# A change to a kernel

A Trainium2 kernel in raw Bass. Each change is traced through the code before it is run; then its result is given, and at the end why.

## The inputs

From the reference program:

~~~python
D_MODEL = 1024
BATCH = 1
SEQ = 256
DEPTH = 1
GRID_W = 64
CTX_LEN = 256
D_MIX = D_MODEL
D_FOURIER = D_MIX // 4
FOURIER_GROUPS = 4
D_FG = D_FOURIER // FOURIER_GROUPS
HEAD_DIM = 64
NA_HEADS = (D_MIX // 2) // HEAD_DIM
D_NA = NA_HEADS * HEAD_DIM
D_CONV = D_MIX - D_FOURIER - D_NA
CONV_WIDTH = 3
D_IN_PROJ = D_FOURIER + 3 * D_NA + 3 * D_CONV
NA_KH = 8
NA_KW = 16
NA_QB = 16
NA_KB = 32
N_GROUPS = 4
EXPERTS_PER_GROUP = 8
N_EXPERTS = N_GROUPS * EXPERTS_PER_GROUP
TOP_K = 2
D_EXPERT = 512
EPS = 1e-6
NEG_INF = -1e30
DEPTH_2 = 4
N_HEADS = D_MODEL // HEAD_DIM
SWA_KV_HEADS = max(1, N_HEADS // 8)
N_MIXERS = 3
SB_BLOCK = 128
MOBA_BLOCK = 256
MOBA_TOPK = 3
MOBA_QCHUNK = 16
SWA_WINDOW = 128
ROPE_THETA = 10000.0
D_FF = -(-8 * D_MODEL // (3 * 256)) * 256
_drawn_inputs = setup_inputs
def setup_inputs(seed=0):
    out = dict(first_inputs(seed))
    for name, value in second_inputs(seed + 1).items():
        if name != "x":
            out[name + "_2"] = value
    return out
def setup_inputs(seed=0):
    import zlib
    import numpy as np
    out = dict(_drawn_inputs(seed))
    spreads = {}
    factors = {'norm2': 2.68,
     'rpb': 8.0,
     'b_rg': 8.0,
     'b_re': 5.396,
     'norm_gain_2': 4.065,
     'moba_qk_gain_2': 8.0,
     'swa_qk_gain_2': 8.0,
     'swa_sinks_2': 200.0}
    for name, (base, spread) in spreads.items():
        noise = np.random.default_rng([zlib.crc32(name.encode()), seed]).standard_normal(out[name].shape)
        drawn = base * np.exp(spread * noise) if base else spread * noise
        out[name] = __import__('jax').numpy.asarray(drawn.astype(out[name].dtype))
    for name, factor in factors.items():
        out[name] = (out[name] * factor).astype(out[name].dtype)
    return out
~~~

## The kernel

This version passes the check below. Parts that the changes do not touch are left out, as marked.

~~~python
from contextlib import ExitStack
import numpy as np
import concourse.bass as bass
from concourse import mybir
F32 = mybir.dt.float32
F32R = mybir.dt.float32r
ALU = mybir.AluOpType
ACT = mybir.ActivationFunctionType
AX = mybir.AxisListType
P = 128
D = 1024
KT = D // P
T = 256
TT = T // P
HD = 64
# ... lines 16 to 21 left out
PAIRS = D // (2 * HD)
# ... lines 23 to 27 left out
FT = DFF // P
GU = FT // 2
MODS = 6 * KT
RING = 3
SLOT = 4096
TRI = 3 * P
LAYERS = 4
CAP = 32
PACK = 2
KINDS = ("sb", "moba", "swa", "sb")
# ... lines 38 to 63 left out
FIRST = {}
_at = 0
for _name, _n, _ in PHASES:
    FIRST[_name] = _at
    _at += _n
def build(nc, ins, out):
    layers = range(LAYERS)
    ctx = ExitStack()
    with ctx:
# ... lines 73 to 85 left out
        xT = sb("xT", [P, KT, T])
        xsq = sb("xsq", [P, KT, T])
        xn = sb("xn", [P, KT, T])
        hT = sb("hT", [P, KT, T])
# ... lines 90 to 115 left out
        bank = [ctx.enter_context(nc.psum_tensor(f"bank{i}", [P, 512], F32)) for i in range(8)]
        def cst(name, lo=0, n=None):
            a, b = CONST[name]
            return const[:, a + lo:(a + lo + n) if n else b]
        def vc(name, lo=0, n=None):
# ... lines 121 to 135 left out
        flat = lambda t: t[:, :, :].rearrange("p k t -> p (k t)")
# ... lines 137 to 147 left out
        parts = (0, 7, 14, 18, FT)
# ... lines 149 to 160 left out
        full = split_views(ring, xsq, xn, hT, mixT, work, qk, qn, qr, vv)
        part = split_views([as_parts(f"ring{s}", [P, SLOT]) for s in range(RING)],
# ... lines 163 to 166 left out
        def tiles_at(name, n, at=0):
# ... lines 168 to 172 left out
        part["xsq"], part["hT"], part["hid"] = tiles_at("xsq", KT), tiles_at("hT", KT), tiles_at("work", FT)
        part["hid_hi"] = [tiles_at(n, 2) for n in ("qk", "qn", "qr")] + [tiles_at(n, KT)[:, 2 * c:2 * c + 2, :] for n in ("xn", "hT") for c in range(4)]
        mix_hi, mix_lo = tiles_at("work", KT, 2 * KT * T), tiles_at("mixT", KT)
# ... lines 176 to 181 stand in the diff
        gained_hi, gained_lo = tiles_at("work", KT), tiles_at("work", KT, KT * T)
        piece_hi = [w_out_hi[1], w_out_hi[0], nc.alloc_sbuf_tensor_at("piece_hi2", [P, KT, P], F32R, offset=offset["qn"])[:, :, :]]
        piece_hi = [b.rearrange("p k n -> p (k n)") for b in piece_hi]
        vv_all = flat(xn).rearrange("p (t d) -> p t d", t=TT)
        htok = flat(xn).rearrange("p (t d) -> p t d", t=TT)
# ... lines 187 to 202 left out
        used = [sem(f"used{s}") for s in range(RING)]
# ... lines 204 to 210 left out
        ada_used, ada_taken, mods_taken = sem("ada_used"), sem("ada_taken"), sem("mods_taken")
# ... lines 212 to 216 left out
        y_done, x_done = sem("y_done"), sem("x_done")
# ... lines 218 to 222 left out
        sk = {n: sem("sb_" + n) for n in (
            "qk_ready", "v_ready", "scores", "zm_ready", "spread", "ln", "sp_ready", "sp_high", "sp_low", "suffix",
            "w_ready", "a_ready", "o_done", "o_ready")}
        sf = {n: sem("sf_" + n) for n in (
            "qk_proj", "squared", "ssum", "ln", "rinv", "qn_ready", "rope", "rot", "qr_ready", "v_ready", "scores",
            "s_ready", "mx", "m_ready", "sink_in", "e_ready", "rs", "p_ready", "t_done", "pt_act", "pt_dve",
            "o_done", "o_ready")}
# ... lines 230 to 238 left out
        attn_hi, attn_lo, o_low, piece_used = (sem(n) for n in ("attn_hi", "attn_lo", "o_low", "piece_used"))
        w_hi, w_lo, h_hi, h_lo, f_hi, f_lo, tile_done = (
            sem(n) for n in ("w_hi", "w_lo", "h_hi", "h_lo", "f_hi", "f_lo", "tile_done"))
        ffn_silu, ffn_hid, gu_sum, half_added = sem("ffn_silu"), sem("ffn_hid"), sem("gu_sum"), sem("half_added")
        stored = sem("stored")
# ... lines 244 to 246 left out
        def split_count(i, step, down=False):
            return (GU + KT) * i + (GU if down else 0) + step
# ... lines 249 to 252 left out
        def steps(eng, lo, hi, body):
            rounds = (hi - lo) // RING
            if rounds >= 2:
                with eng.Fori(0, rounds) as r:
                    for s in range(RING):
                        body(lo + s, r)
            else:
                rounds = 0
            for step in range(lo + RING * rounds, hi):
                body(step, 0)
# ... lines 263 to 268 left out
        def halves_copied(i, step, f):
            return (4 * GU - 1) * i + 4 * step + f
        def gu_hi(step, f):
# ... lines 272 to 277 stand in the diff
            with eng.If(fits == 1):
# ... lines 279 to 310 left out
        GROUP = 3
# ... lines 312 to 319 left out
        def paired(i):
            return PAIRED + i
# ... lines 322 to 326 left out
        DOTTED, DOTS = 9, 24
# ... lines 328 to 354 left out
        def out_splits(layer):
            return piece_splits(layer) + PIECES * (KINDS[layer] in SPLIT)
        def split_norms(layer, ffn):
            return 2 * KT + 6 + KT * (2 * layer + split_before(layer + ffn))
# ... lines 359 to 372 left out
        x_parts, ctx_parts = (part["xsq"], part["hT"]), (ctx_tiles[:, 1, :, :], ctx_tiles[:, 0, :, :])
# ... lines 374 to 386 left out
        def _(sp):
# ... lines 388 to 394 left out
            for name, count, width in PHASES:
# ... lines 396 to 441 left out
                elif name == "v_0":
                    for c, m in enumerate((6, 7)):
                        load(c, 0)
                        sp.wait_ge(ada_used, ada_place(m) - 2)
                        sp.dma_start(ada_buffer(m), ins["ada2"][m]).then_inc(side_landed[m - 6], 16)
                else:
                    steps(sp, 0, count, load)
# ... lines 449 to 457 stand in the diff
            pool.wait_ge(rest_loaded, 16)
# ... lines 459 to 503 left out
        def _(pe):
# ... lines 505 to 538 left out
            def split_product(dst, w, x, start, stop, shared=False):
                for a, b in ((0, 0), (0, 1), (1, 0)):
                    m = mm(dst, w[a], x[b], start=start and (a, b) == (0, 0), stop=stop and a == 1, skip_group_check=shared)
                return m
# ... lines 543 to 545 left out
            def high_product(dst, w, x, start):
                mm(dst[:, :], w, both(*x), start=start, stop=False)
            def low_product(dst, w, x, stop):
                return mm(dst[:, 0:T], w, x[0], start=False, stop=stop)
            def chunk3(n, cols):
                return slot(n)[:, 0:KT * cols].rearrange("p (k n) -> p k n", k=KT)
            def spread_row():
                pe.wait_ge(pool_made, 3)
                pe.wait_ge(x_done, KT * 2 + 4)
# ... lines 555 to 585 stand in the diff
                c = d // 4
# ... lines 587 to 589 left out
                for step in range(k0, k1):
                    k = MIX_ORDER[step]
                    if d % 4 == 0 and step % 2 == 0:
                        pe.wait_ge(attn_lo, 3 * NA_PAIRS + 4 * c + step // 2 + 1)
# ... lines 594 to 630 left out
            def group_rows(g, place, lo=0, hi=GROUP):
                for c, m in enumerate(chunks_of(g)):
                    if not lo <= c < hi:
                        continue
                    if m in SUMMED:
                        sum_rows(m, group_bank(place, c))
                        continue
                    wait_ada(pe, m)
                    four_tiles(group_bank(place, c), c2_wide, ada_buffer(m).rearrange("p (k n) -> p k n", k=KT)).then_inc(
                        spare_used if m == SPARE else ada_used, 1)
# ... lines 641 to 678 left out
            def pair_project(dst, x, j, tokens, ready=None):
                pe.wait_ge(attn_lo, 3 * j + x + 1)
                lo = w_pair_lo[x].rearrange("p (k n) -> p k n", k=KT)
# ... lines 682 to 846 left out
            def expert(e, h, p):
                pe.wait_ge(comb_sel, e + 1)
                mm(bank[3][:, 0:T], cst("ones")[0:E, :], comb_e[:, 0:T], start=True, stop=True).then_inc(comb_bc, 1)
                w_gu = [expert_chunk(c, h, p).rearrange("p (k n) -> p k n", k=4) for c in range(2)]
# ... lines 851 to 878 left out
            def rest():
                norm_twice()
                for i in layers:
# ... lines 882 to 888 left out
                    def sb_values(c):
                        for kk in range(4):
                            p = 4 * c + kk
                            hi = piece_hi[p % 3].rearrange("p (k n) -> p k n", k=2)
                            lo = part["w_piece"](piece_chunk(i, p), kk).rearrange("p (k n) -> p k n", k=2)
                            pe.wait_ge(attn_lo, piece_splits(i) + p + 1)
# ... lines 895 to 905 stand in the diff
                            p = V_PIECES + 2 * j + f
                            hi = piece_hi[p % 3].rearrange("p (k n) -> p k n", k=KT)
                            lo = part["w_piece"](piece_chunk(i, p), p % 4).rearrange("p (k n) -> p k n", k=KT)
                            pe.wait_ge(attn_lo, piece_splits(i) + p + 1)
                            for k in range(KT):
                                m = split_product(bank[0][:, f * T:(f + 1) * T], (hi[:, k, :], lo[:, k, :]),
                                                  (part["xsq"][:, k, :], part["hT"][:, k, :]), k == 0, k == KT - 1)
                            m.then_inc(piece_used if p % 4 < 3 else used[piece_chunk(i, p) % RING], 1)
                    def sb_output(j):
# ... lines 915 to 944 left out
                    def sb():
                        for c in range(2):
                            sb_values(c)
                        for j in range(PAIRS):
# ... lines 949 to 954 left out
                            if i == 0 and j == 1:
                                pe.wait_ge(ada_taken, 2)
                            if j >= 1:
                                sb_suffix(j - 1)
                            if j == 0:
                                if i == 0:
                                    group_rows(1, "attn", 1)
# ... lines 962 to 968 stand in the diff
                        lo = part["w_piece"](piece_chunk(i, p), p % 4).rearrange("p (k n) -> p k n", k=KT)
                        pe.wait_ge(attn_lo, piece_splits(i) + p + 1)
                        if f == 0 and g > 0:
                            pe.wait_ge(sf["qn_ready"], 4 * (g - 1) + 2 * x + 2)
                        elif f == 0 and x == 1:
                            pe.wait_ge(sk["v_ready"], 4 * split_before(i) + 2)
# ... lines 975 to 995 left out
                    def moba_turn(j):
                        pe.wait_ge(sf["p_ready"], j + 1)
                        for h in range(2):
                            c = j % 2 * 2 + h
                            for at in range(0, TRI, P):
                                m = nc.tensor.transpose(bank[4 + c][:, at:at + P], prob_l[:, c, at:at + P], cst("ident"))
                        m.then_inc(sf["t_done"], 1)
                    def moba_output(j):
                        pe.wait_ge(sf["pt_act"], j + 1)
                        if j > 0:
                            pe.wait_ge(o_low, PAIRS * i + j)
                        for kt in range(TT):
                            (a, b), (c, d) = tri(kt)
                            for h in range(2):
                                m = mm(bank[3][64 * h:64 * h + 64, a:b], vv_all[:, kt, P * j + 64 * h:P * j + 64 * h + 64], probT_l[:, h, c:d],
                                       start=kt == 0, stop=kt == TT - 1, skip_group_check=True)
                        m.then_inc(sf["o_done"], 1)
                    def moba():
# ... lines 1014 to 1017 left out
                        for g in range(FOURS):
# ... lines 1019 to 1028 left out
                            if g > 0:
                                moba_output(2 * g - 2)
                                moba_turn(2 * g - 1)
                            if g < FOURS - 1:
                                moba_project(g + 1, 0, 1)
# ... lines 1034 to 1044 stand in the diff
                        w = chunk3(n, 3 * P)
                        project(bank[0][:, 0:T], w, 0, hT, x0)
                        project(bank[0][:, T:2 * T], w, P, hT).then_inc(sw["k_proj"], 1)
                        rows(bank[1][:, 0:T].rearrange("p (t n) -> p t n", t=TT), w, 2 * P, P, hT).then_inc(used[n % RING], 1)
                        pe.wait_ge(sw["squared"], 1)
                        mm(bank[2][:, :], cst("headones"), xsq[:, 0:2, :], start=True, stop=True).then_inc(sf["ssum"], 1)
# ... lines 1051 to 1078 left out
                    def swa_values(j):
                        pe.wait_ge(sf["pt_act"], base + j + 1)
                        pe.wait_ge(sf["pt_dve"], j + 1)
                        if j > 0:
                            pe.wait_ge(o_low, PAIRS * i + j)
                        for kt in range(TT):
                            (a, b), (c, d) = tri(kt)
                            for h in range(2):
                                m = mm(bank[3][64 * h:64 * h + 64, a:b], vv[:, kt, 64 * group(j):64 * group(j) + 64], probT_l[:, h, c:d],
                                       start=kt == 0, stop=kt == TT - 1, skip_group_check=True)
                        m.then_inc(sf["o_done"], 1)
                    def swa():
# ... lines 1091 to 1097 left out
                        pe.wait_ge(sw["k_ready"], 1)
# ... lines 1099 to 1106 stand in the diff
                                swa_query(j, KT // 2, KT)
# ... lines 1108 to 1128 stand in the diff
                        for f in range(4):
                            pe.wait_ge(gu_sum, 4 * (GU * i + step - 1) + f + 1)
                            pe.wait_ge(w_hi, 4 * split_count(i, step) + f + 1)
                            for k in range(KT):
                                high_product(bank[f], gu_hi(step, f)[:, k, :], (part["xsq"][:, k, :], part["hT"][:, k, :]), k == 0)
                            pe.wait_ge(w_lo, 4 * split_count(i, step) + f + 1)
# ... lines 1135 to 1167 left out
                    def down(step, r):
                        n = n1 + step
                        if step >= RING - 1:
                            pe.wait_ge(x_done, KT * (3 + 2 * i) + step - (RING - 1) + RING * r)
                        b = bank[5 + step % RING]
# ... lines 1173 to 1188 stand in the diff
                                    m = low_product(b, lo, x, k == FT - 1)
                                else:
                                    m = split_product(b[:, 0:T], (hi, lo), x, k == 0, k == FT - 1)
                            m.then_inc(tile_done if f < 3 else used[n % RING], 1)
# ... lines 1193 to 1196 left out
        def _(act):
            A = nc.scalar.activation
            def copy(o, i):
                return nc.scalar.copy(o, i)
# ... lines 1201 to 1270 left out
            def cast_out(c, p):
                if c == 1:
                    wait_chunk(act, FIRST["out_0"] + 1)
                elif p == 2:
                    wait_chunk(act, FIRST["out_0"])
                elif p == 1:
                    act.wait_ge(na["k_landed"], 16 * (NA_PAIRS + 1))
                else:
                    act.wait_ge(na["q_landed"], 16 * (NA_PAIRS + 2))
                copy(out_hi[c][p], full["w_piece"](FIRST["out_0"] + c, p)).then_inc(attn_hi, 1)
# ... lines 1281 to 1426 left out
            for i in layers:
# ... lines 1428 to 1435 left out
                def cast_out(c, f):
                    n = FIRST[f"out_{i + 1}"] + c
                    if f == 0:
                        wait_chunk(act, n)
                    copy(w_out_hi[f], full["w_gu"](n, f)).then_inc(attn_hi, 1)
                def sb():
# ... lines 1442 to 1447 left out
                    def exponent(j):
                        act.wait_ge(sk["w_ready"], base + j + 1)
                        A(probT_l[:, :, 0:TRI], prob_l[:, 2:4, 0:TRI], ACT.Exp).then_inc(sk["a_ready"], 1)
                    def mixed(j):
                        act.wait_ge(sk["o_done"], base + j + 1)
                        copy(mix_hi[:, j, :], bank[3][:, 0:T]).then_inc(sk["o_ready"], 1)
# ... lines 1454 to 1459 stand in the diff
                            act.wait_ge(sk["zm_ready"], base + j)
                            if j >= 2:
                                act.wait_ge(sk["suffix"], base + j - 1)
                            A(lne, zm[(j - 1) % 2], ACT.Abs).then_inc(sk["spread"], 1)
                            act.wait_ge(sk["spread"], 2 * (base + j) - 1)
                            A(lne, lne, ACT.Exp, scale=-1.0).then_inc(sk["spread"], 1)
                            act.wait_ge(sk["spread"], 2 * (base + j))
                            A(lne, lne, ACT.Ln, bias=1.0).then_inc(sk["ln"], 1)
                        if j >= 2:
                            exponent(j - 2)
                        if j >= 1:
                            act.wait_ge(sk["sp_ready"], base + j)
                            copy(sp_hi, soft_l[:, 2:4, :]).then_inc(sk["sp_high"], 1)
# ... lines 1473 to 1476 left out
                        if j < PAIRS:
                            wait_piece_used(act, i, V_PIECES + 2 * j + 1)
# ... lines 1479 to 1485 stand in the diff
                    mixed(PAIRS - 1)
                    cast_out(0, 2)
                    cast_out(0, 3)
# ... lines 1489 to 1505 left out
                def moba_taken(j):
                    act.wait_ge(sf["t_done"], j + 1)
                    for h in range(2):
                        m = copy(probT_l[:, h, 0:TRI], bank[4 + j % 2 * 2 + h][:, 0:TRI])
                    m.then_inc(sf["pt_act"], 1)
# ... lines 1511 to 1513 left out
                def moba():
# ... lines 1515 to 1518 left out
                    for g in range(FOURS):
# ... lines 1520 to 1538 left out
                        if g > 0:
# ... lines 1540 to 1552 stand in the diff
                def swa_inverse(n, cols, dst_ln, dst):
# ... lines 1554 to 1572 left out
                def swa():
                    act.wait_ge(sw["k_proj"], 1)
                    copy(k_raw, bank[0][:, :])
                    A(xsq[:, 0:2, :], pair_of(bank[0]), ACT.Square).then_inc(sw["squared"], 1)
                    swa_inverse(1, pair_of(bank[2]), xn[:, 0:2, :], xn[:, 2:4, :])
# ... lines 1578 to 1590 stand in the diff
                            act.wait_ge(sf["t_done"], base + j - 1)
# ... lines 1592 to 1602 left out
                else:
                    moba()
                group_out(paired(i), "pairs")
                n0 = FIRST[f"gu_{i}"]
# ... lines 1607 to 1617 stand in the diff
                        wait_used(act, n0 - 1)
                    elif f < 3:
                        act.wait_ge(tile_done, 3 * split_count(i, step - 1, down) + f + 1 + 3 * RING * r)
                    else:
# ... lines 1622 to 1628 stand in the diff
                    else:
                        wait_used(act, n0 + step)
                    copy(gu_sums(step, f), bank[f][:, T:2 * T]).then_inc(half_copied, 1)
                def silu(step):
                    act.wait_ge(gu_sum, 4 * (GU * i + step) + 2)
                    if step == 0:
                        wait_used(act, n0)
                        A(gact[0][:, 0, :], gu_sums(0, 0), ACT.Silu, bias=gate_shift)
                        A(gact[0][:, 1, :], gu_sums(0, 1), ACT.Silu).then_inc(ffn_silu, 1)
                    else:
                        A(gact[step % RING][:, :, :], gact[step % RING][:, :, :], ACT.Silu).then_inc(ffn_silu, 1)
# ... lines 1640 to 1693 left out
                for step in range(1, GU):
                    gate_up(step)
# ... lines 1696 to 1718 stand in the diff
                        split(step, r, f, True)
                steps(act, 1, KT, down)
        @block.vector
        def _(dve):
            V = nc.vector
            count = {}
# ... lines 1725 to 1744 left out
                    V.scalar_tensor_tensor(part["hT"][:, k, :], xn[:, k, :], mod[:, shift + k:shift + k + 1], part["xsq"][:, k, :].bitcast(F32),
                                           ALU.add, ALU.subtract).then_inc(h_lo, 1)
# ... lines 1747 to 1751 left out
            def update(c, f, n, a, g):
# ... lines 1753 to 1764 left out
            def add_squares(e, k0, k1):
                for k in range(k0, k1):
                    dve.wait_ge(sq_ready, tiles_before(e) + k + 1)
                    if k > 1:
                        dve.wait_ge(sq_added, (KT - 2) * (e - 5) + k - 1)
                    V.tensor_tensor(xsq[:, 0, :], xsq[:, 0, :], xsq[:, k, :], ALU.add).then_inc(sq_added, 1)
# ... lines 1771 to 1819 left out
            def low_out(c, step):
                p = OUT_PIECES[step]
                dve.wait_ge(attn_hi, 3 * NA_PAIRS + 4 * c + step + 1)
                V.tensor_tensor(part["w_piece"](FIRST["out_0"] + c, p), full["w_piece"](FIRST["out_0"] + c, p), out_hi[c][p].bitcast(F32),
                                ALU.subtract).then_inc(attn_lo, 1)
# ... lines 1825 to 1851 left out
                    V.tensor_reduce(stat[:, 0, :], soft[:, :, :], AX.X, ALU.max).then_inc(na["step"], 1)
# ... lines 1853 to 1902 left out
            def take_mods(g):
                chunks = chunks_of(g)
                i, lo, n = chunks[0] // 12, 4 * (chunks[0] % 12), 4 * len(chunks)
# ... lines 1906 to 1916 left out
            def dots(i, d0, d1):
                mod = mods(i)
                for d in range(d0, d1):
                    m, q = 12 * i + d // 4, d % 4
                    if q == 0:
                        wait_ada(dve, m)
                    w = ada_buffer(m)[:, q * D:(q + 1) * D]
                    r = V.tensor_tensor_reduce(w, w, c2_row[:, :], 1.0, 0.0, ALU.mult, ALU.add, mod[:, d:d + 1])
                    if q == 3:
                        r.then_inc(ada_used, 1)
# ... lines 1927 to 2059 left out
            for i in layers:
# ... lines 2061 to 2065 left out
                def low_out(c, f):
                    n = FIRST[f"out_{i + 1}"] + c
                    dve.wait_ge(attn_hi, out_splits(i) + 4 * c + f + 1)
                    V.tensor_tensor(part["w_gu"](n, f), full["w_gu"](n, f), w_out_hi[f][:, :, :].bitcast(F32),
                                    ALU.subtract).then_inc(attn_lo, 1)
# ... lines 2071 to 2155 left out
                def moba_scale(j):
                    r = j % 2
                    dve.wait_ge(sf["e_ready"], j + 1)
                    V.reciprocal(stat[:, 4 * r + 3, :], stat[:, 4 * r + 2, :]).then_inc(sf["rs"], 1)
                    dve.wait_ge(sf["rs"], j + 1)
                    for q, (a, b) in enumerate(((0, P), (P, TRI))):
                        m = V.tensor_tensor(prob_l[:, 2 * r:2 * r + 2, a:b], prob_l[:, 2 * r:2 * r + 2, a:b],
                                            stat[:, 4 * r + 3, q:4:2].unsqueeze(2).broadcast_to([P, 2, b - a]), ALU.mult)
                    m.then_inc(sf["p_ready"], 1)
                def moba():
# ... lines 2166 to 2192 left out
                            low_piece(i, at + 8)
# ... lines 2194 to 2201 stand in the diff
                    low_out(0, 2)
                    low_out(0, 3)
# ... lines 2204 to 2238 left out
                def swa():
# ... lines 2240 to 2256 left out
                    swa_normed(0)
# ... lines 2258 to 2267 stand in the diff
                            swa_maxima(j - 1)
# ... lines 2269 to 2281 left out
                else:
                    moba()
                def gained_low(k):
                    dve.wait_ge(h_hi, split_norms(i, True) + k + 1)
# ... lines 2286 to 2296 stand in the diff
                    dve.wait_ge(half_copied, halves_copied(i, step, f))
                    V.tensor_tensor(gu_sums(step, f), bank[f][:, 0:T], gu_sums(step, f), ALU.add).then_inc(gu_sum, 1)
                def product(step):
                    dve.wait_ge(ffn_silu, GU * i + step + 1)
                    dve.wait_ge(gu_sum, 4 * (GU * i + step + 1))
# ... lines 2302 to 2311 left out
                def scale_gate():
                    dve.wait_ge(tile_done, 3 * split_count(i, 0) + 1)
                    V.tensor_reduce(gate_shift, bank[0][:, 0:2], AX.X, ALU.add)
                    V.tensor_tensor(gact[2][:, 0, :], bank[5][:, 0:T], rinv[:, :], ALU.mult).then_inc(gu_sum, 1)
                n_out, e = FIRST[f"out_{i + 1}"], 5 + 2 * i
                for f in range(4):
                    update(0, f, n_out, 1 + i, 2)
# ... lines 2319 to 2364 stand in the diff
                    if d < KT - 1:
                        V.scalar_tensor_tensor(xT[:, d, :], bank[5 + d % RING][:, T:2 * T], mod[:, 5 * KT + d:5 * KT + d + 1], xT[:, d, :],
                                               ALU.mult, ALU.add).then_inc(half_added, 1)
                        dve.wait_ge(half_added, (4 + KT - 1) * i + 4 + d + 1)
                    V.scalar_tensor_tensor(xT[:, d, :], bank[5 + d % RING][:, 0:T], mod[:, 5 * KT + d:5 * KT + d + 1], xT[:, d, :],
                                           ALU.mult, ALU.add).then_inc(x_done, 1)
                def down(step, r):
                    for f in range(4):
                        if f == 2:
                            gated(step - 1)
                        split(step, r, f, True)
# ... lines 2376 to 2389 left out
def constants():
# ... lines 2391 to 2396 left out
    half, d = HD // 2, i % HD
    rot = np.zeros((P, P))
    lo = i[d < half]
# ... lines 2400 to 2409 left out
    sb = [k < q, k + P < q[:, P:]]
# ... lines 2411 to 2440 left out
def lay_out(a):
# ... lines 2442 to 2478 left out
    swa = f["swa_w_in_2"][0]
    for i, kind in enumerate(KINDS):
# ... lines 2481 to 2484 left out
        else:
            w = f["moba_w_in_2"][0] if kind == "moba" else f["sb_w_in_2"][i // 3]
            half = np.arange(P) // (HD // 2) * HD + np.arange(P) % (HD // 2)
            tiles = [[at + P * j + np.arange(P) for j in (2 * c, 2 * c + 1) for at in (0, D)] if kind == "sb" else
                     [at + 2 * P * c + x + half for at in (0, D) for x in (0, HD // 2)] for c in range(PAIRS // 2)]
# ... lines 2490 to 2510 left out
~~~

## The check

Each version is built for the chip and then run in the instruction-level simulator with its race detector on. The run must end, and the outputs must be finite and agree with the reference within bounds. A version can fail by a data race, a semaphore race, a deadlock, NaN or inf, wrong values, a read of memory that it has not written, or a refusal by the build. The simulator fills memory that was never written with NaN and refuses most reads of bytes that still belong to an earlier tile. The race detector takes semaphore waits and drains, with what follows from them, as order. Queue order serves between TensorE's matmuls and transposes, except in the row-tile case below; on another engine it does not order a compute instruction's write after an earlier compute instruction's read, whatever the distance. It also counts as data races, when nothing orders them, two engines on one PSUM bank and 32-partition quadrant, reads included; two matmuls from different row tiles of one tiling mode into one bank and quadrant; and two Pool instructions in which different Q7 cores both read or both write the same 16 partitions, the cores being counted from each operand's start partition. A wait on an engine's compute instruction covers its earlier compute instructions. Most reads of SBUF or PSUM bytes last written under another tensor's name are refused, padding included.

## Change 1, to the kernel above

~~~diff
--- before.py
+++ after.py
@@ -176,6 +176,7 @@
         w_out_hi = [nc.alloc_sbuf_tensor_at("w_out_hi0", [P, KT, P], F32R, offset=offset["const_sb"] + 4 * CONST["dft"][0]),
                     nc.alloc_sbuf_tensor_at("w_out_hi1", [P, KT, P], F32R, offset=offset["gact0"])]
         w_out_hi = [t[:, :, :] for t in w_out_hi] + part["whi"][0:2]
+        first_down_hi = flat(w_out_hi[0])[:, 0:P * parts[1]]
         first_gu_hi = [nc.alloc_sbuf_tensor_at(f"first_gu_hi{f}", [P, KT, P], F32R, offset=offset[n])[:, :, :] for f, n in enumerate(("qk", "qr"))]
         second_gu_hi = [nc.alloc_sbuf_tensor_at(f"second_gu_hi{f}", [P, KT, P], F32R, offset=offset["work"] + 4 * (2 * KT * T + f * KT * P))[:, :, :]
                         for f in range(2)]
@@ -272,6 +273,11 @@
             if step == 0:
                 return first_gu_hi[f] if f < 2 else w_out_hi[f - 2]
             return second_gu_hi[f] if step == 1 and f < 2 else part["whi"][f]
+        def down_hi(step, f):
+            return first_down_hi if (step, f) == (0, 0) else part["whd"][f]
+        DOWN_ORDER = (0, 2, 3, 1)
+        def down_split(i, step, f):
+            return 4 * split_count(i, step, True) + (DOWN_ORDER.index(f) if step == 0 else f) + 1
         def moe_branches(eng, expert, packed, before=None, last=None, rest=None):
             eng.wait_ge(win_ready, 1)
             fits = eng.value_load(win[0:1, 0:1], min_val=0, max_val=1)
@@ -449,9 +455,11 @@
                 if name == "mix":
                     for dst, src, landed_in in behind:
                         sp.dma_start(dst, src).then_inc(landed_in, 16)
+            sp.wait_ge(x_done, KT * (2 + 2 * LAYERS) - 1)
+            sp.dma_start(out[:, 0:KT - 1, :], xT[:, 0:KT - 1, :]).then_inc(stored, 16)
             sp.wait_ge(x_done, KT * (2 + 2 * LAYERS))
-            sp.dma_start(out, xT[:, :, :]).then_inc(stored, 16)
-            sp.wait_ge(stored, 16)
+            sp.dma_start(out[:, KT - 1:KT, :], xT[:, KT - 1:KT, :]).then_inc(stored, 16)
+            sp.wait_ge(stored, 32)
         @block.gpsimd
         def _(pool):
             pool.wait_ge(bias_loaded, 16)
@@ -555,31 +563,37 @@
                 for c in range(2):
                     m = mm(bank[6 + c][:, :], cst("ones"), c2_spread[:, 512 * c:512 * (c + 1)], start=True, stop=True)
                 m.then_inc(row_made, 1)
-            def out_proj(i, last_output=None):
-                for c in range(2):
-                    n = FIRST[f"out_{i + 1}"] + c
-                    for f in range(4):
-                        if (c, f) == (1, 0):
-                            pe.wait_ge(ada_taken, paired(i) + 1)
-                        x = [(mix_hi[:, k, :], mix_lo[:, k, :]) for k in range(KT)]
-                        hi_k, lo_k = ([t[:, k, :] for k in range(KT)] for t in (w_out_hi[f], part["w_gu"](n, f)))
-                        if c == 0:
-                            pe.wait_ge(attn_hi, out_splits(i) + f + 1)
-                            for k in range(KT):
-                                if (f, k) == (0, KT - 1):
-                                    if last_output:
-                                        last_output()
-                                    pe.wait_ge(o_low, PAIRS * (i + 1))
-                                high_product(bank[4 + f], hi_k[k], x[k], k == 0)
-                        pe.wait_ge(attn_lo, out_splits(i) + 4 * c + f + 1)
-                        for k in range(KT):
-                            if c == 0:
-                                m = low_product(bank[4 + f], lo_k[k], x[k], k == KT - 1)
-                            else:
-                                m = split_product(bank[f][:, 0:T], (hi_k[k], lo_k[k]), x[k], k == 0, k == KT - 1)
-                        m.then_inc(y_done if f < 3 else used[n % RING], 1)
-                        if (i, c, f) == (0, 1, 1):
-                            spread_row()
+            def out_high(i, f, k0, k1):
+                pe.wait_ge(attn_hi, out_splits(i) + f + 1)
+                for k in range(k0, k1):
+                    pe.wait_ge(o_low, PAIRS * i + k + 1)
+                    high_product(bank[4 + f], w_out_hi[f][:, k, :], (mix_hi[:, k, :], mix_lo[:, k, :]), k == 0)
+            def out_low(i, f, k0, k1):
+                n = FIRST[f"out_{i + 1}"]
+                pe.wait_ge(attn_lo, out_splits(i) + f + 1)
+                for k in range(k0, k1):
+                    m = low_product(bank[4 + f], part["w_gu"](n, f)[:, k, :], (mix_hi[:, k, :], mix_lo[:, k, :]), k == KT - 1)
+                if k1 == KT:
+                    m.then_inc(y_done if f < 3 else used[n % RING], 1)
+            def out_proj(i):
+                out_high(i, 1, 0, KT - 1)
+                out_high(i, 0, KT - 1, KT)
+                out_low(i, 0, KT - 1, KT)
+                out_high(i, 1, KT - 1, KT)
+                out_low(i, 1, 0, KT)
+                for f in range(2, 4):
+                    out_high(i, f, 0, KT)
+                    out_low(i, f, 0, KT)
+                n = FIRST[f"out_{i + 1}"] + 1
+                pe.wait_ge(ada_taken, paired(i) + 1)
+                for f in range(4):
+                    pe.wait_ge(attn_lo, out_splits(i) + 4 + f + 1)
+                    for k in range(KT):
+                        m = split_product(bank[f][:, 0:T], (w_out_hi[f][:, k, :], part["w_gu"](n, f)[:, k, :]), (mix_hi[:, k, :], mix_lo[:, k, :]),
+                                          k == 0, k == KT - 1)
+                    m.then_inc(y_done if f < 3 else used[n % RING], 1)
+                    if (i, f) == (0, 1):
+                        spread_row()
             MIX_TILES = ((0, 0), (0, T), (2, 0), (2, T), (1, 0), (1, T), (6, 0), (7, 0))
             MIX_ORDER = (0, 1, 2, 3, 6, 7, 4, 5)
             def mix_out(d, k0, k1):
@@ -895,11 +909,15 @@
                             for k in range(2):
                                 at = 2 * kk + k
                                 if c == 0:
+                                    pe.wait_ge(h_hi, split_norms(i, False) + at + 1)
+                                for t in range(TT):
+                                    for w in (hi, lo):
+                                        mm(bank[(1, 4)[c] + t][:, :], part["xsq"][:, at, t * P:(t + 1) * P], w[:, k, :],
+                                           start=at == 0 and w is hi, stop=False)
+                                if c == 0:
                                     pe.wait_ge(h_lo, split_norms(i, False) + at + 1)
                                 for t in range(TT):
-                                    m = split_product(bank[(1, 4)[c] + t][:, :],
-                                                      tuple(part[x][:, at, t * P:(t + 1) * P] for x in ("xsq", "hT")),
-                                                      (hi[:, k, :], lo[:, k, :]), at == 0, at == KT - 1)
+                                    m = mm(bank[(1, 4)[c] + t][:, :], part["hT"][:, at, t * P:(t + 1) * P], hi[:, k, :], start=False, stop=at == KT - 1)
                             m.then_inc(piece_used if kk < 3 else used[piece_chunk(i, p) % RING], 1)
                     def sb_queries(j):
                         for f in range(2):
@@ -962,7 +980,12 @@
                         pe.wait_ge(ada_taken, paired(i))
                         group_rows(paired(i), "pairs")
                         sb_output(PAIRS - 2)
+                        pe.wait_ge(sk["zm_ready"], base + PAIRS)
+                        out_high(i, 0, 0, 3)
                         sb_suffix(PAIRS - 1)
+                        out_high(i, 0, 3, KT - 1)
+                        out_low(i, 0, 0, KT - 1)
+                        sb_output(PAIRS - 1)
                     def moba_project(g, x, f):
                         p = V_PIECES + 4 * g + 2 * x + f
                         hi = piece_hi[p % 3].rearrange("p (k n) -> p k n", k=KT)
@@ -1034,11 +1057,14 @@
                             if g > 0:
                                 moba_output(2 * g - 1)
                             moba_scores(g)
-                        group_rows(paired(i), "pairs", 0, 2)
+                        group_rows(paired(i), "pairs")
                         moba_turn(PAIRS - 2)
-                        group_rows(paired(i), "pairs", 2)
+                        moba_turn(PAIRS - 1)
                         moba_output(PAIRS - 2)
-                        moba_turn(PAIRS - 1)
+                        out_high(i, 0, 0, 4)
+                        moba_output(PAIRS - 1)
+                        out_high(i, 0, 4, KT - 1)
+                        out_low(i, 0, 0, KT - 1)
                     def swa_keys():
                         n = FIRST["kv"]
                         wait_chunk(pe, n)
@@ -1099,8 +1125,12 @@
                         for j in range(1, PAIRS + 2):
                             if j < PAIRS:
                                 swa_query(j, 0, KT // 2)
+                            if j == PAIRS:
+                                group_rows(paired(i), "pairs", 0, 1)
                             if j <= PAIRS:
                                 swa_rotate(j - 1)
+                            if j == PAIRS + 1:
+                                group_rows(paired(i), "pairs", 1)
                             if j >= 3:
                                 swa_values(j - 3)
                             if j < PAIRS:
@@ -1108,21 +1138,22 @@
                             if j <= PAIRS:
                                 swa_scores(j - 1)
                             if j == PAIRS + 1:
-                                group_rows(paired(i), "pairs", 1)
+                                pe.wait_ge(sf["s_ready"], base + PAIRS)
+                                out_high(i, 0, 0, KT - 2)
                             if j >= 2:
                                 swa_turn(j - 2)
-                            if j == PAIRS:
-                                group_rows(paired(i), "pairs", 0, 1)
                             if j < PAIRS:
                                 swa_square_sum(j)
+                        out_high(i, 0, KT - 2, KT - 1)
+                        out_low(i, 0, 0, KT - 1)
+                        swa_values(PAIRS - 1)
                     if KINDS[i] == "swa":
                         swa()
                     elif KINDS[i] == "sb":
                         sb()
                     else:
                         moba()
-                    pe.wait_ge(o_low, PAIRS * (i + 1) - 1)
-                    out_proj(i, {"sb": lambda: sb_output(PAIRS - 1), "swa": lambda: swa_values(PAIRS - 1), "moba": lambda: moba_output(PAIRS - 1)}[KINDS[i]])
+                    out_proj(i)
                     n0 = FIRST[f"gu_{i}"]
                     def gate_up(step):
                         n = n0 + step
@@ -1173,16 +1204,16 @@
                         for f in range(4):
                             def operands(k):
                                 at = (k - parts[f]) * P
-                                return (part["whd"][f][:, at:at + P], part["w_down"](n, f)[:, at:at + P],
+                                return (down_hi(step, f)[:, at:at + P], part["w_down"](n, f)[:, at:at + P],
                                         (part["hid_hi"][k // 2][:, k % 2, :], part["hid"][:, k, :]))
                             if step < KT - 1:
-                                pe.wait_ge(w_hi, 4 * split_count(i, step, True) + f + 1 + 4 * RING * r)
+                                pe.wait_ge(w_hi, down_split(i, step, f) + 4 * RING * r)
                                 for k in range(parts[f], parts[f + 1]):
                                     if step == 0:
                                         pe.wait_ge(f_lo, GU * i + k // 2 + 1)
                                     hi, lo, x = operands(k)
                                     high_product(b, hi, x, k == 0)
-                            pe.wait_ge(w_lo, 4 * split_count(i, step, True) + f + 1 + 4 * RING * r)
+                            pe.wait_ge(w_lo, down_split(i, step, f) + 4 * RING * r)
                             for k in range(parts[f], parts[f + 1]):
                                 hi, lo, x = operands(k)
                                 if step < KT - 1:
@@ -1454,6 +1485,8 @@
                     for j in range(PAIRS + 1):
                         if j >= 3:
                             mixed(j - 3)
+                        if j == PAIRS:
+                            cast_out(0, 0)
                         if j < PAIRS - 1:
                             cast_piece(i, V_PIECES + 2 * (j + 1))
                         if j >= 1:
@@ -1479,7 +1512,6 @@
                             copy(qk[:, :], bank[0][:, :]).then_inc(sk["qk_ready"], 1)
                         if i == 0 and j == PAIRS - 2:
                             group_out(2, "step")
-                    cast_out(0, 0)
                     mixed(PAIRS - 2)
                     cast_out(0, 1)
                     exponent(PAIRS - 1)
@@ -1540,13 +1572,13 @@
                             moba_high(2 * g - 1)
                         if g < FOURS - 2:
                             cast_piece(i, at + 8)
+                    cast_out(0, 0)
+                    cast_out(0, 1)
                     moba_exp(PAIRS - 2)
-                    cast_out(0, 0)
                     moba_exp(PAIRS - 1)
                     moba_taken(PAIRS - 2)
-                    cast_out(0, 1)
+                    moba_taken(PAIRS - 1)
                     moba_high(PAIRS - 2)
-                    moba_taken(PAIRS - 1)
                     moba_high(PAIRS - 1)
                     cast_out(0, 2)
                     cast_out(0, 3)
@@ -1578,13 +1610,11 @@
                     swa_raw(0)
                     swa_inverse(2, bank[2][:, 0:T], xn[:, 0, :], xn[:, 2, :])
                     for j in range(1, PAIRS + 3):
-                        if j == PAIRS + 1:
-                            cast_out(0, 0)
                         if j >= 3:
                             act.wait_ge(sf["o_done"], base + j - 2)
                             copy(mix_hi[:, j - 3, :], bank[3][:, 0:T]).then_inc(sf["o_ready"], 1)
-                        if j == PAIRS + 1:
-                            cast_out(0, 1)
+                        if j in (PAIRS, PAIRS + 1):
+                            cast_out(0, j - PAIRS)
                         if j < PAIRS:
                             swa_raw(j)
                         if 2 <= j < PAIRS + 2:
@@ -1607,11 +1637,11 @@
                 n1 = FIRST[f"down_{i}"]
                 def split(step, r, f, down=False):
                     n = (n1 if down else n0) + step
-                    if down and step == 0 and f < 2:
-                        if f == 0:
-                            act.wait_ge(tile_done, 3 * split_count(i, GU))
-                        else:
+                    if down and step == 0:
+                        if f == 1:
                             wait_used(act, n - 1)
+                    elif down and step == 1 and f == 0:
+                        act.wait_ge(tile_done, 3 * split_count(i, GU))
                     elif not down and step == 0:
                         act.wait_ge(y_done, 3 + 6 * i + (f + 2 if f > 1 else 1))
                     elif not down and step == 1:
@@ -1622,7 +1652,7 @@
                         wait_used(act, n - 1, r)
                     if not down and step == 2 and f < 2:
                         act.wait_ge(h_lo, split_norms(i, True) + 2 * KT)
-                    copy(part["whd"][f] if down else gu_hi(step, f), (full["w_down"] if down else full["w_gu"])(n, f)).then_inc(w_hi, 1)
+                    copy(down_hi(step, f) if down else gu_hi(step, f), (full["w_down"] if down else full["w_gu"])(n, f)).then_inc(w_hi, 1)
                 def half(step, f):
                     if f < 3:
                         act.wait_ge(tile_done, 3 * split_count(i, step) + f + 1)
@@ -1696,23 +1726,25 @@
                 def hidden(p):
                     act.wait_ge(ffn_hid, GU * i + p + 1)
                     copy(part["hid_hi"][p], hid[:, 2 * p:2 * p + 2, :]).then_inc(f_hi, 1)
-                for p in range(3):
-                    half(GU - 1, p)
-                    if p == 2:
-                        silu(GU - 1)
-                    hidden(p)
+                half(GU - 1, 0)
+                hidden(0)
                 wait_chunk(act, n1)
                 split(0, 0, 0, True)
-                half(GU - 1, 3)
+                for p in range(1, 4):
+                    hidden(p)
+                half(GU - 1, 1)
+                for p in range(4, 7):
+                    hidden(p)
+                split(0, 0, 2, True)
+                half(GU - 1, 2)
+                silu(GU - 1)
+                split(0, 0, 3, True)
                 if i + 1 in layers:
                     log_exp_tables()
-                for p in range(3, GU):
+                split(0, 0, 1, True)
+                half(GU - 1, 3)
+                for p in range(7, GU):
                     hidden(p)
-                    if p == 4:
-                        split(0, 0, 1, True)
-                    if p == 6:
-                        for f in range(2, 4):
-                            split(0, 0, f, True)
                 def down(step, r):
                     wait_chunk(act, n1 + step, r)
                     for f in range(4):
@@ -2194,8 +2226,8 @@
                     moba_maxima(PAIRS - 2)
                     moba_maxima(PAIRS - 1)
                     moba_scale(PAIRS - 2)
+                    moba_scale(PAIRS - 1)
                     low_out(0, 0)
-                    moba_scale(PAIRS - 1)
                     low_mix(sf, PAIRS - 1, PAIRS - 2)
                     low_out(0, 1)
                     low_mix(sf, PAIRS, PAIRS - 1)
@@ -2258,10 +2290,10 @@
                     for j in range(1, PAIRS + 2):
                         if j <= PAIRS:
                             swa_turned(j - 1)
+                        if j == PAIRS + 1:
+                            low_out(0, 0)
                         if j >= 2:
                             swa_scale(j - 2)
-                        if j == PAIRS + 1:
-                            low_out(0, 0)
                         if j >= 3:
                             low_mix(sf, base + j - 2, j - 3)
                         if j <= PAIRS:
@@ -2286,11 +2318,12 @@
                     V.scalar_tensor_tensor(gained_lo[:, k, :], xT[:, k, :], gain[:, 2, k:k + 1], gained_hi[:, k, :].bitcast(F32),
                                            ALU.mult, ALU.subtract).then_inc(h_lo, 1)
                 def split(step, r, f, down=False):
-                    dve.wait_ge(w_hi, 4 * split_count(i, step, down) + f + 1 + 4 * RING * r)
                     n = FIRST[f"down_{i}" if down else f"gu_{i}"] + step
                     if down:
-                        m = V.tensor_tensor(part["w_down"](n, f), full["w_down"](n, f), part["whd"][f].bitcast(F32), ALU.subtract)
+                        dve.wait_ge(w_hi, down_split(i, step, f) + 4 * RING * r)
+                        m = V.tensor_tensor(part["w_down"](n, f), full["w_down"](n, f), down_hi(step, f).bitcast(F32), ALU.subtract)
                     else:
+                        dve.wait_ge(w_hi, 4 * split_count(i, step) + f + 1 + 4 * RING * r)
                         m = V.tensor_tensor(part["w_gu"](n, f), full["w_gu"](n, f), gu_hi(step, f).bitcast(F32), ALU.subtract)
                     m.then_inc(w_lo, 1)
                 def add_half(step, f):
@@ -2319,46 +2352,53 @@
                     low_out(1, f)
                     if f == 1:
                         split(0, 0, 0)
-                    if f == 3:
-                        split(0, 0, 1)
                 take_mods(paired(i))
+                split(0, 0, 1)
                 dve.wait_ge(h_hi, split_norms(i, True) + 1)
                 V.tensor_tensor(shift_parts[:, :, 1], mods(i)[:, 3 * KT:4 * KT], shift_parts[:, :, 0].bitcast(F32), ALU.subtract)
                 for k in range(4):
                     gained_low(k)
                 add_squares(e, 1, 4)
-                for f in range(4):
+                update(1, 0, n_out + 1, 1 + i, 2)
+                split(0, 0, 2)
+                add_squares(e, 4, 5)
+                gained_low(4)
+                for f in range(1, 3):
                     update(1, f, n_out + 1, 1 + i, 2)
-                    if f < 2:
-                        split(0, 0, f + 2)
-                    if f < 3:
-                        add_squares(e, f + 4, f + 5)
-                    gained_low(f + 4)
+                add_squares(e, 5, 6)
+                gained_low(5)
+                update(1, 3, n_out + 1, 1 + i, 2)
+                add_squares(e, 6, 7)
+                gained_low(6)
+                split(0, 0, 3)
+                gained_low(7)
                 if i == 0:
                     dve.wait_ge(row_made, 1)
                 normalise_split(e, split_norms(i, True) + KT, 2, mods(i), 3 * KT)
                 scale_gate()
                 for step in range(1, GU):
                     gate_up(step)
-                    if i + 1 in layers:
-                        dots(i + 1, DOTS * (step - 1) // (GU - 1), DOTS * step // (GU - 1))
+                    if i + 1 in layers and step < GU - 1:
+                        dots(i + 1, DOTS * (step - 1) // (GU - 2), DOTS * step // (GU - 2))
                 def hidden(p):
                     dve.wait_ge(f_hi, GU * i + p + 1)
                     two = slice(2 * p, 2 * p + 2)
                     V.tensor_tensor(part["hid"][:, two, :], hid[:, two, :], part["hid_hi"][p].bitcast(F32), ALU.subtract).then_inc(f_lo, 1)
-                for p in range(3):
-                    add_half(GU - 1, p)
+                add_half(GU - 1, 0)
+                hidden(0)
+                split(0, 0, 0, True)
+                for p in range(1, 4):
                     hidden(p)
+                add_half(GU - 1, 1)
+                for p in range(4, 7):
+                    hidden(p)
+                add_half(GU - 1, 2)
+                for f in DOWN_ORDER[1:]:
+                    split(0, 0, f, True)
                 add_half(GU - 1, 3)
-                split(0, 0, 0, True)
                 product(GU - 1)
-                for p in range(3, GU):
+                for p in range(7, GU):
                     hidden(p)
-                    if p == 4:
-                        split(0, 0, 1, True)
-                    if p == 6:
-                        for f in range(2, 4):
-                            split(0, 0, f, True)
                 def gated(d):
                     mod = mods(i)
                     wait_used(dve, FIRST[f"down_{i}"] + d)
~~~

### Trace

1. Hunks in order.
- `first_down_hi` is a 896-column view of `w_out_hi[0]`.
- `down_hi`, `DOWN_ORDER` and `down_split` are new.
- SP stores `out` in two DMAs, with `stored` reaching 32.
- PE `out_proj` becomes `out_high`/`out_low` plus a loop (banks 4 to 7 for c=0, 0 to 3 for c=1; semaphores `attn_hi`, `attn_lo`, `o_low`, `y_done`, `used`).
- `sb_values` reorders its three products and adds an `h_hi` wait.
- The tails of `sb`, `moba` and `swa` on PE hold parts of `out_high(i, 0, ..)` and `out_low(i, 0, ..)`.
- PE `down` uses `down_hi` and `down_split`.
- ACT moves `cast_out` and the moba tail calls, changes the waits of `split`, and reorders the hidden phase.
- DVE moves `low_out`, `moba_scale`, the gate/up splits, the updates, the dots and the hidden phase.

2. View sizes. D_FF is -(-8192 // 768) * 256 = 2816, so FT = 22, GU = 11 and `parts` = (0, 7, 14, 18, 22). `P * parts[1]` = 896 fits the 1024 columns of `flat(w_out_hi[0])`. `operands(k)` for f=0 reaches at = 768 and ends at 896. The dtype stays F32R. Closed.

3. Store. Columns 0 to 6 wait for `x_done` at KT*(2+2*LAYERS)-1 and column 7 for the full count. `x_done` is incremented by DVE once per update in d order, so one less than the total covers tiles 0 to 6. The two DMAs touch disjoint bytes, and the last wait is 32 = 2*16. Closed.

4. Does `out_proj` still accumulate each bank from start to stop? For f=0 in sb the high parts are 0..3, 3..7, then 7..8 in `out_proj`; low parts are 0..7 and 7..8, with stop at k = 7. Moba has 0..4, 4..7; swa has 0..6, 6..7; both finish in `out_proj`. `k == 0` starts once, and `m.then_inc` occurs only for `k1 == KT`, once per f. `high_product` writes all 512 columns with `both(*x)` and the low part adds to columns 0:T. The order of `y_done` increments stays f=0, 1, 2. Closed on counts.

5. Could bank 4 still be in use when `out_high(i, 0, ..)` starts it? In sb the added wait is `zm_ready` at base + PAIRS, a DVE or ACT step after the last scores. In swa it is `sf["s_ready"]` at base + PAIRS. In moba it follows `moba_turn(PAIRS - 1)`, which writes banks 6 and 7, and `moba_output(PAIRS - 2)`, which waits for `pt_act` at PAIRS - 1, the copy out of banks 4 and 5. `out_high` for f=2 in bank 6 comes after `moba_output(PAIRS - 1)`, which waits for the last copy. Some consumers are left out, so full proof is not available; the printed waits point the right way.

6. Order in moba: PE issues both turns, needing `p_ready` = PAIRS; DVE now runs `moba_scale(PAIRS - 1)` before `low_out(0, 0)`, and ACT has cast both `cast_out(0, 0)` and `cast_out(0, 1)` before the exponentials. No wait cycle appears in the printed lines: `moba_exp` depends on maxima that precede `moba_scale` on DVE. Closed.

7. First down step, with new order. ACT casts f = 0, 2, 3, 1; DVE splits 0, then `DOWN_ORDER[1:]`, the same order. `down_split(i, 0, f)` gives base + 1, 4, 2, 3 for f = 0, 1, 2, 3, matching the increments of `w_hi` and `w_lo`. For step > 0 it gives f + 1. Counts agree.

8. Is `first_down_hi` free at its write? `w_out_hi[0]` is also `gu_hi(0, 2)`. ACT's `half(GU - 1, 0)` waits for a `tile_done` of step 10, and PE finished step 0 before. Closed. Whether `whd[2]`, `whd[3]` overlap `whi` depends on views in left-out lines; the halves 1 and 2 issued before them imply tiles 0 to 1 and 0 to 2 are done.

9. Now the wait for `whd[0]` in the later steps. The printed chain is `if down and step == 0`, then `elif down and step == 1 and f == 0: act.wait_ge(tile_done, 3 * split_count(i, GU))`, and further on `elif f < 3:` with `3 * split_count(i, step - 1, down) + f + 1 + 3 * RING * r`. The caller is `steps(act, 1, KT, down)`. There `rounds = (8 - 1) // 3 = 2`, so `eng.Fori(0, 2)` runs with bodies traced for step = 1, 2, 3, and step = 7 follows with r = 0.

10. The Python test `step == 1` is decided once while the body is traced, and serves both r = 0 and r = 1. Round 0 is real step 1: `whd[0]` was not used by step 0 (that was `first_down_hi`), so waiting for all gate/up tiles is enough. Round 1 is real step 4. The replaced wait had asked for `3 * split_count(i, 0, True) + 1 + 9`, which for i = 0 is 33 + 10 = 43: tile 0 of real step 3. The new wait asks for 33 without any r term, and is already met.

11. Does another line order ACT's step 4 write of `whd[0]` after PE's step 3 reads? ACT's preceding splits are real step 3: f=0 waits for tile 0 of step 2, f=1 and f=2 for tiles 1 and 2 of step 2, f=3 `wait_used(act, n - 1, r)` for step 2. `wait_chunk(act, n1 + 4, ...)` concerns a slot of a ring of 3, released by step 1. All of these reach step 2 at most. Step 3's f=0 products read `down_hi(3, 0)` = `part["whd"][0]` after the `w_hi` wait, and nothing on ACT waits for them before its copy.

12. DVE too: `split(3, r, 0, True)` reads `down_hi(step, f).bitcast(F32)`, which is `whd[0]`, after the `w_hi` of step 3. ACT's step 4 copy waits for no `w_lo` and no `tile_done` above step 2 tiles. The removed wait covered this read through PE's `w_lo` wait. Hence the write is unordered with two reads on other engines; the architecture overview in the Trainium skill says engines run in parallel and synchronize only through semaphores.

13. Remaining places. The dots now finish by step GU - 2: DOTS * 9 // 9 = 24, still full. `sb_values` waits for `h_hi` before reading `xsq` and for `h_lo` before `hT`; start is on the hi weight of at = 0 only, stop on the last product. No fault there.

14. Forecast: the missing r term leaves `whd[0]` rewritten for step 4 with no order after step 3's reads, in the first layer already. A detector working from semaphore order reports this on any timing. Wrong values could follow from it, but the race comes first.

Verdict before the run: it fails with a data race (chance of passing: 4 in 100).

### Result

The version failed with a data race.

~~~text
RaceCondition: Single-core race (core 0)
WRITE(mixT_parts_59) without proper synchronization with prior op READ(mixT_parts_59) which is PE instruction #4974, but this WRITE is only synchronized with PE instructions through #4973.
Prior Instruction I-4535 :  PE Matmult wait:S[w_hi]>=57 out=[dt.float32@bank5_set:[[512, 128], [1, 512]]] in=[dt.float32r@acts_65_set+8448:[[18296, 128], [8312, 2], [1, 256]], dt.float32r@mixT_parts_59_set:[[2048, 128], [1, 128]]] start_tensor_calc=True stop_tensor_calc=False tile_size=(128, 128) tile_position=(0, 0) 
Current Instruction I-21414 : ACT TensorCopy wait:S[tile_done]>=33 out=[dt.float32r@mixT_parts_59_set:[[2048, 128], [1, 896]]] in=[dt.float32@ring0_set:[[4096, 128], [1, 896]]]  update:S[w_hi]++1
~~~

## Trying a fix

Steps 10 to 12 found it: PE's `w_hi` 57 is real step 3, f=0; ACT's `tile_done` 33 guards real step 4, which needs 43. Step 6 missed another overwrite: `moba_taken(PAIRS - 1)` writes `probT_l` unordered with `moba_output(PAIRS - 2)`, whose reads now follow `moba_turn(PAIRS - 1)`.

~~~diff
--- before.py
+++ after.py
@@ -1578,6 +1578,6 @@
                     moba_exp(PAIRS - 1)
                     moba_taken(PAIRS - 2)
+                    moba_high(PAIRS - 2)
                     moba_taken(PAIRS - 1)
-                    moba_high(PAIRS - 2)
                     moba_high(PAIRS - 1)
                     cast_out(0, 2)
@@ -1642,5 +1642,5 @@
                             wait_used(act, n - 1)
                     elif down and step == 1 and f == 0:
-                        act.wait_ge(tile_done, 3 * split_count(i, GU))
+                        act.wait_ge(tile_done, 3 * split_count(i, GU) + (3 * RING + 1) * r)
                     elif not down and step == 0:
                         act.wait_ge(y_done, 3 + 6 * i + (f + 2 if f > 1 else 1))
~~~

Round 0 keeps 33 and round 1 waits for 43, tile 0 of step 3, which also covers the DVE read. In moba, `moba_high(PAIRS - 2)` likely waits for `o_done`, so the next `probT_l` write follows PE's reads; PE needs `pt_act` at PAIRS - 1 there, and `o_low` for the outputs before it, so no cycle appears. The main risk is a later-layer fault, such as the banks of the moved `group_rows`, whose lines are left out. Chance of passing: 77 in 100.

The patched version passed the check.

The patched version passed, so the two hunks together suffice in the simulator; it was not run on a chip. Neither ran alone, and the `moba_taken` hunk answers no message. The waits cure the fault and keep the early round 0 write. Given up is ACT's back-to-back `moba_taken` pair. That `moba_high` waits for `o_done` was a guess at left-out lines. Peeling `down(1, 0)` out of `steps` would be another place.

## Why change 1 failed

The first fault turns on the code's static test: a body traced once serves every round. Before the change the `elif f < 3` branch, whose wait ends in `3 * RING * r`, protected the buffer in each round.

The second fault follows from the rule that a single buffer may be refilled only after its last reader. Before the change PE issued `moba_output(PAIRS - 2)` ahead of `moba_turn(PAIRS - 1)`, so the `t_done` that `moba_taken(PAIRS - 1)` awaits already covered those reads of `probT_l`. ACT's `moba_high(PAIRS - 2)` stood in between as well. The change removed both, and the first run stopped in layer 0, before the moba layer.

Both rest on the Trainium skill's architecture overview: engines order only through semaphores, and unsynced access is a real hazard. A chip could overwrite weights or probabilities while they are read; no run shows how often.

The trace in hindsight. The forecast was right, by the real cause. Steps 9 to 11 decided it. Step 12 adds DVE's step 3 read of the same buffer; the message does not name it, but the printed lines show it, and the patched version covers it, since tile 0 of step 3 follows PE's `w_lo` wait. Step 6 is false in closing the moba order, because it looked only for a wait cycle and not for the reuse of `probT_l`. In the patched version `moba_high(PAIRS - 2)` in between restores the order, presumably by a wait for `o_done` in its left-out lines. Steps 5 and 8 rested partly on left-out lines (bank consumers, the `whd`/`whi` overlap). The passing simulator run shows no failure there, and says nothing about a chip.

To carry over. When a special case such as `step == 1` is added inside a body that a runtime loop repeats, check that its wait still holds for the later rounds, where the same body stands for step 4, and that the round term was not dropped. When calls are reordered, look for the reuse of a single buffer as well as for a wait cycle.
